# Rework of the first sorting pass: per-quad one-hots, ranks from a biased triangular matmul with scanned totals, and a new pass-one schedule

A Trainium2 kernel in Tile, reviewed for correctness before it was run.

## The reference

~~~python
import numpy as np
def setup_inputs():
    num_nodes, num_edges, dim = 4096, 65536, 128
    src = np.random.randint(0, num_nodes, size=num_edges)
    dst = np.random.randint(0, num_nodes, size=num_edges)
    return {
        "node_features": np.random.randn(num_nodes, dim).astype(np.float32),
        "edge_index_src": src.astype(np.int32),
        "edge_index_dst": dst.astype(np.int32),
    }
def reference(node_features: np.ndarray, edge_index_src: np.ndarray,
              edge_index_dst: np.ndarray) -> np.ndarray:
    num_nodes, dim = node_features.shape
    output = np.zeros((num_nodes, dim), dtype=np.float32)
    for i in range(len(edge_index_src)):
        output[edge_index_dst[i]] += node_features[edge_index_src[i]]
    return output
import numpy as _np_drawn
_drawn = setup_inputs
def setup_inputs():
    _np_drawn.random.seed(219964988)
    return _drawn()
~~~

## The kernel before

This version passed the check below.

~~~python
from contextlib import ExitStack
import concourse.bass as bass
import concourse.tile as tile
from concourse import bass_utils, mybir
from concourse._compat import with_exitstack
from concourse.masks import make_identity, make_lower_triangular
P = 128
F32 = mybir.dt.float32
BF16 = mybir.dt.bfloat16
I32 = mybir.dt.int32
U16 = mybir.dt.uint16
OP = mybir.AluOpType
AX = mybir.AxisListType
NB = 32
NCH = 24
NJ = 22
NH = NCH // 2
NQ = NCH // 4
QH = NQ // 2
CODE0 = 0x2000
ROW0 = P + (CODE0 >> 7)
KG = 8
GROUPS = (4, 8, 8, 4)
GE = 2
GB = 6
@with_exitstack
def kernel_body(
    ctx: ExitStack,
    tc: tile.TileContext,
    node_features: bass.AP,
    edge_index_src: bass.AP,
    edge_index_dst: bass.AP,
    out: bass.AP,
):
    nc = tc.nc
    N, D = node_features.shape
    E = edge_index_src.shape[0]
    T = E // P
    src32 = edge_index_src.tensor.reshape([E]).bitcast(I32)
    dst32 = edge_index_dst.tensor.reshape([E]).bitcast(I32)
    cst = ctx.enter_context(tc.tile_pool(name="cst", bufs=1))
    flagp = ctx.enter_context(tc.tile_pool(name="flagp", bufs=1))
    dram = ctx.enter_context(tc.tile_pool(name="dram", bufs=1, space=bass.MemoryType.DRAM))
    fmax = flagp.tile([P, 8], F32, name="fmax")
    flag_i = flagp.tile([1, 1], I32, name="flag_i")
    x3d = dram.tile([ROW0 + N, 3 * P], BF16, name="x3d")
    ident = cst.tile([P, P], F32, name="ident")
    make_identity(nc, ident[:])
    with ExitStack() as fast:
        fast.enter_context(tc.manual_schedule())
        _fast(fast, tc, node_features, src32, dst32, out, ident, fmax, flag_i, x3d, T)
    over = nc.values_load(flag_i[0:1, 0:1], min_val=0, max_val=1)
    with tc.If(over > 0):
        _general(tc, node_features, edge_index_src, edge_index_dst, out, ident)
def _fast(ctx, tc, X, src32, dst32, out, ident, fmax, flag_i, x3d, T):
    nc = tc.nc
    V, S, G, PE = nc.vector, nc.scalar, nc.gpsimd, nc.tensor
    COPY = mybir.ActivationFunctionType.Copy
    sb1 = ctx.enter_context(tc.tile_pool(name="sb1", bufs=1))
    sb2 = ctx.enter_context(tc.tile_pool(name="sb2", bufs=2))
    xg = ctx.enter_context(tc.tile_pool(name="xg", bufs=GB))
    ps = ctx.enter_context(tc.tile_pool(name="ps", bufs=2, space=bass.MemoryType.PSUM))
    NT = NCH * NJ
    raw = sb1.tile([P, 7 * NT], I32, name="raw", tag="c1")
    rawd = raw[:, :2 * NT].rearrange("p (t w) -> p t w", w=2)
    raws = raw[:, 2 * NT:4 * NT].rearrange("p (t w) -> p t w", w=2)
    blk_i = raw[:, 4 * NT:5 * NT]
    code_i = raw[:, 5 * NT:6 * NT]
    sblk_i = raw[:, 6 * NT:]
    nc.sync.dma_start(out=rawd[:, :T, :], in_=bass.AP(dst32, 0, [[2 * T, P], [2, T], [1, 2]]))
    nc.scalar.dma_start(out=raws[:, :T, :], in_=bass.AP(src32, 0, [[2 * T, P], [2, T], [1, 2]]))
    V.memset(rawd[:, T:, :], 4096)
    V.memset(raws[:, T:, :], 0)
    NX = 4
    BX = NB // NX
    xf = []
    for i in range(NX):
        xf.append(xg.tile([P, BX, P], F32, name="xf", tag="xg"))
        nc.sync.dma_start(out=xf[i][:], in_=X[i * BX * P:(i + 1) * BX * P, :].rearrange(
            "(s p) f -> p s f", p=P))
    identb = sb1.tile([P, P], BF16, name="identb")
    before = sb1.tile([P, P], BF16, name="before")
    ones = sb1.tile([P, P], BF16, name="ones")
    upto = sb1.tile([P, P], BF16, name="upto")
    iota = sb1.tile([P, P], U16, name="iota")
    iotas = sb1.tile([P, P], U16, name="iotas")
    zrow = sb1.tile([P, 3 * P], BF16, name="zrow")
    V.tensor_copy(out=identb[:], in_=ident[:])
    G.memset(ones[:], 1.0)
    G.affine_select(out=before[:], in_=ones[:], pattern=[[1, P]], base=0,
                    channel_multiplier=-1, compare_op=OP.is_gt, fill=0.0)
    G.affine_select(out=upto[:], in_=ones[:], pattern=[[-1, P]], base=0,
                    channel_multiplier=1, compare_op=OP.is_ge, fill=0.0)
    G.iota(iota[:], pattern=[[1, P]], base=0, channel_multiplier=0)
    G.iota(iotas[:], pattern=[[1, P]], base=CODE0 >> 7, channel_multiplier=0)
    psi = ps.tile([P, 2, P // 2], I32, name="psi", tag="psi", bufs=1)
    V.tensor_copy(out=psi[:, 0], in_=iota[:].bitcast(I32))
    V.tensor_copy(out=psi[:, 1], in_=iotas[:].bitcast(I32))
    piota, piotas = psi[:, 0].bitcast(U16), psi[:, 1].bitcast(U16)
    G.memset(zrow[:], 0.0)
    nc.sync.dma_start(out=x3d[:P, :], in_=zrow[:])
    nc.sync.dma_start(out=x3d[P:ROW0, :], in_=zrow[:ROW0 - P, :])
    p2b = [sb1.tile([P, NCH, P], BF16, name=f"p2b{i}") for i in range(2)]
    for t in p2b:
        G.memset(t[:, :NH, 64:], 0.0)
        G.memset(t[:, NH:, :64], 0.0)
    d_lo = rawd[:, :, 0]
    s_lo = raws[:, :, 0]
    kdh = [sb1.tile([P, NJ, NH], BF16, name=f"kd{h}") for h in range(2)]
    kb = sb1.tile([P, NQ, NJ, 4], BF16, name="kb")
    ka = sb1.tile([P, NQ, NJ, 4], U16, name="ka")
    V.tensor_single_scalar(out=blk_i, in_=d_lo, scalar=7, op=OP.logical_shift_right)
    for h in range(2):
        V.tensor_copy(out=kdh[h][:], in_=blk_i.rearrange("p (j c) -> p j c", c=NCH)[
            :, :, h * NH:(h + 1) * NH])
    oh1 = [sb1.tile([P, NJ, QH, NB, 4], BF16, name=f"oh1{h}", tag=f"o{h}") for h in range(2)]
    def oh1s(h):
        for b in range(NB):
            V.tensor_single_scalar(
                out=oh1[h][:].rearrange("p j q b l -> p (j q) b l")[:, :, b, :],
                in_=kdh[h][:].rearrange("p j (q l) -> p (j q) l", l=4),
                scalar=float(b), op=OP.is_equal)
    oh1s(0)
    V.tensor_scalar(out=code_i, in0=s_lo, scalar1=127, scalar2=7,
                    op0=OP.bitwise_and, op1=OP.logical_shift_left)
    V.scalar_tensor_tensor(out=code_i, in0=d_lo, scalar=127, in1=code_i,
                           op0=OP.bitwise_and, op1=OP.bitwise_or)
    V.tensor_single_scalar(out=sblk_i, in_=s_lo, scalar=7, op=OP.logical_shift_right)
    oh1s(1)
    def by_quad(t):
        return t.rearrange("p (j q l) -> p q j l", q=NQ, l=4)
    x3 = sb1.tile([P, NB, 3, P], BF16, name="x3")
    def x_part(i, v):
        part = x3[:, i * BX:(i + 1) * BX, v, :]
        S.activation(out=part, in_=xf[i][:], func=COPY, scale=-1.0)
        if v < 2:
            G.dma_start(out=xf[i][:], in_=part, accum_op=OP.add)
        else:
            at = ROW0 + i * BX * P
            nc.sync.dma_start(
                out=x3d[at:at + BX * P, :].rearrange("(s p) w -> p s w", p=P),
                in_=x3[:, i * BX:(i + 1) * BX, :, :].rearrange("p s v f -> p s (v f)"))
    for i in range(NX):
        x_part(i, 0)
    S.activation(out=kb[:], in_=by_quad(sblk_i), func=COPY, bias=1.0)
    S.activation(out=ka[:], in_=by_quad(code_i), func=COPY, bias=float(CODE0))
    kab = ka[:].bitcast(BF16)
    cum1 = [sb1.tile([P, NJ, QH, NB, 4], BF16, name=f"cum1{h}", tag=f"c{h}") for h in range(2)]
    def flat(t):
        return t[:].rearrange("p j q b l -> p j (q b l)")
    psb1 = ps.tile([P, 512], F32, name="psb1", tag="psA", bufs=3)
    for j in range(NJ):
        PE.matmul(out=psb1[:, :384], lhsT=before[:], rhs=flat(oh1[0])[:, j],
                  start=j == 0, stop=j == NJ - 1)
    S.copy(out=flat(cum1[0])[:, 0], in_=psb1[:, :384])
    def counts():
        c, o = flat(cum1[1]), flat(oh1[1])
        for j in range(NJ):
            psc = ps.tile([P, 512], F32, name="psc", tag="psA", bufs=3)
            todo = [(before, o[:, j])]
            if j >= 1:
                todo.append((ones, o[:, j - 1]))
            if j >= 2:
                todo += [(upto, o[:, j - 2]), (identb, c[:, j - 2])]
            for i, (w, rhs) in enumerate(todo):
                PE.matmul(out=psc[:, :384], lhsT=w[:], rhs=rhs, start=i == 0,
                          stop=i == len(todo) - 1)
            S.copy(out=c[:, j], in_=psc[:, :384])
            yield
    counting = counts()
    v1 = {}
    def spread1(q):
        v1[q] = sb2.tile([P, NJ, 2, NB, 4], BF16, name="v1", tag="t1")
        for k, key in ((0, kab), (1, kb[:])):
            V.tensor_tensor(out=v1[q][:, :, k], in0=oh1[q // QH][:, :, q % QH],
                            in1=key[:, q, :, None, :].to_broadcast([P, NJ, NB, 4]), op=OP.mult)
            yield
    rank1 = [sb1.tile([P, QH, 4, NJ, 2], BF16, name=f"rank1{h}") for h in range(2)]
    HJ = NJ // 2
    def ranks(h):
        for i in range(2):
            js = slice(i * HJ, (i + 1) * HJ)
            V.tensor_tensor(out=cum1[h][:, js], in0=cum1[h][:, js], in1=oh1[h][:, js], op=OP.mult)
            psr = ps.tile([P, 512], F32, name="psr", tag="psA", bufs=3)
            for b in range(NB):
                PE.matmul(out=psr[:, :HJ * NH], lhsT=identb[:],
                          rhs=cum1[h][:, js, :, b, :].rearrange("p j q l -> p (j q) l"),
                          start=b == 0, stop=b == NB - 1)
            for k in range(2):
                S.copy(out=rank1[h][:, :, :, js, k],
                       in_=psr[:, :HJ * NH].rearrange("p (j q l) -> p q l j", q=QH, l=4))
    def place(q):
        at = (q % 2 * QH + q // 2) * 4
        return slice(at, at + 4)
    sa = sb1.tile([P, NCH, NB], BF16, name="sa")
    sbk = sb1.tile([P, NCH, NB], BF16, name="sbk")
    def onehot(dst, keys2, n, m=P, io=None):
        io = (piota if io is None else io)[:, None, :m].to_broadcast([P, n, m])
        V.tensor_tensor(
            out=dst.rearrange("p i (m k) -> p i m k", k=2),
            in0=io.rearrange("p i (m k) -> p i m k", k=2),
            in1=keys2[:, :, None, :].to_broadcast([P, n, m // 2, 2]), op=OP.is_equal)
    def move1(q, meanwhile=lambda: None):
        psm = ps.tile([P, 512], F32, name="psm", tag="misc", bufs=1)
        for l in range(4):
            if l % 2 == 0:
                p1 = sb2.tile([P, 2, NJ, P], BF16, name="p1", tag="t2")
            onehot(p1[:, l % 2], rank1[q // QH][:, q % QH, l], NJ)
            js = [j for j in range(NJ) if j * NCH + q * 4 + l < T]
            for j in js:
                PE.matmul(out=psm[:, l * 64:(l + 1) * 64], lhsT=p1[:, l % 2, j, :],
                          rhs=v1[q][:, j, :, :, l].rearrange("p k b -> p (k b)"),
                          start=j == js[0], stop=j == js[-1])
            if l == 1:
                meanwhile()
        pv = psm[:, :256].rearrange("p (l k b) -> p l k b", l=4, k=2)
        S.copy(out=sa[:, place(q), :], in_=pv[:, :, 0, :])
        S.copy(out=sbk[:, place(q), :], in_=pv[:, :, 1, :])
    gidx = sb1.tile([P, NCH, KG], I32, name="gidx")
    gkey = sb1.tile([P, NCH, KG, 2], U16, name="gkey")
    gslo = sb1.tile([P, NCH, KG], U16, name="gslo")
    def gather_keys(q):
        cs = place(q)
        code = sa[:, cs, :KG].bitcast(U16)
        V.tensor_single_scalar(out=gslo[:, cs, :], in_=code, scalar=7, op=OP.logical_shift_right)
        V.tensor_single_scalar(out=gkey[:, cs, :, :], scalar=127, op=OP.bitwise_and,
                               in_=code[:, :, :, None].to_broadcast([P, 4, KG, 2]))
        V.scalar_tensor_tensor(out=gidx[:, cs, :], in0=sbk[:, cs, :KG], scalar=float(P),
                               in1=gslo[:, cs, :], op0=OP.mult, op1=OP.add)
    rows, psg, done = {}, {}, []
    def gather(d, q):
        t = xg.tile([P, 4, 3 * P], BF16, name="rows", tag="xg")
        for l in range(4):
            G.indirect_dma_start(
                out=t[:, l, :], out_offset=None, in_=x3d[:, :],
                in_offset=bass.IndirectOffsetOnAxis(ap=gidx[:, place(q).start + l, d:d + 1],
                                                    axis=0))
        rows[d, q] = t
    def gather_sum(d, q):
        oh = sb2.tile([P, 4, P], BF16, name="ohg", bufs=6)
        onehot(oh[:], gkey[:, place(q), d, :], 4)
        if q == 0:
            psg[d] = ps.tile([P, 512], F32, name="psg", tag="pso" if d == 1 else "psg",
                             bufs=2 if d == 1 else 1)
        t = rows.pop((d, q))
        for l in range(4):
            PE.matmul(out=psg[d][:, :3 * P], lhsT=oh[:, l, :], rhs=t[:, l, :],
                      start=q == 0 and l == 0, stop=q == NQ - 1 and l == 3)
        if q == NQ - 1:
            done.append((d, psg.pop(d)))
    def finish():
        for d, pso in done:
            res = sb2.tile([P, P], F32, name="res")
            V.tensor_reduce(out=res[:], in_=pso[:, :3 * P].rearrange("p (v f) -> p f v", v=3),
                            op=OP.add, axis=AX.X, negate=True)
            nc.sync.dma_start(out=out[d * P:(d + 1) * P, :], in_=res[:])
        done.clear()
    order = [(d, q) for q in range(NQ) for d in range(GE)]
    order += [(d, q) for d in range(GE, KG) for q in range(NQ)]
    issued, summed, ready = 0, 0, 0
    def issue(n):
        nonlocal issued
        while issued < min(n, ready):
            gather(*order[issued])
            issued += 1
    def add_up(n):
        nonlocal summed
        while summed < min(n, ready):
            issue(summed + GB)
            gather_sum(*order[summed])
            summed += 1
    def serve(q):
        nonlocal ready
        gather_keys(q)
        ready = GE * (q + 1)
        issue(summed + GB)
    def spread(q):
        for _ in spread1(q):
            pass
    spread(0)
    c, o = flat(cum1[0]), flat(oh1[0])
    fill = spread1(1)
    for j in range(1, NJ):
        V.tensor_tensor(out=c[:, j], in0=c[:, j - 1], in1=o[:, j - 1], op=OP.add)
        if j % 8 == 4:
            next(fill, None)
    for j in range(NJ):
        next(counting)
        if j % 4 == 3 and j // 4 < NX:
            x_part(j // 4, 1)
    ranks(0)
    for i in range(NX):
        x_part(i, 2)
    move1(0)
    move1(1, lambda: serve(0))
    spread(2)
    move1(2, lambda: serve(1))
    spread(3)
    ranks(1)
    serve(2)
    spread(4)
    move1(3)
    add_up(1)
    move1(4, lambda: serve(3))
    spread(5)
    add_up(3)
    move1(5, lambda: serve(4))
    for h in range(2):
        V.tensor_reduce(out=fmax[:, h:h + 1],
                        in_=rank1[h][:, :, :, :, 0].rearrange("p q l j -> p (q l) j"),
                        op=OP.max, axis=AX.XY)
    first = [KG + sum(GROUPS[:g]) for g in range(len(GROUPS))]
    keys2 = {}
    def pass2(g):
        d0, gd = first[g], GROUPS[g]
        g4 = gd // 4
        shape = [P, NCH, g4, NB, 4]
        if g == 0:
            both = sb1.tile([P, 2] + shape[1:], BF16, name="vc2", tag="o1")
            v2, cum2 = both[:, 0], both[:, 1]
            oh2 = sb1.tile(shape, BF16, name="oh2", tag="o0")[:]
        else:
            oh2 = sb1.tile(shape, BF16, name="oh2", tag="c0")[:]
            v2 = sb1.tile(shape, BF16, name="v2", tag="c1")[:]
            cum2 = sb1.tile(shape, BF16, name="cum2", tag="o0")[:]
        ds = slice(d0, d0 + gd)
        W = NB * gd
        def flat2(t):
            return t.rearrange("p c i s k -> p c (i s k)")
        for s in range(NB):
            V.tensor_single_scalar(
                out=oh2[:, :, :, s, :], in_=sbk[:, :, ds].rearrange("p c (i k) -> p c i k", k=4),
                scalar=float(s + 1), op=OP.is_equal)
        yield
        psb = ps.tile([P, 512], F32, name="psb", tag="misc", bufs=1)
        for h in range(2):
            for c in range(NH):
                PE.matmul(out=psb[:, h * W:(h + 1) * W], lhsT=before[:],
                          rhs=flat2(oh2)[:, h * NH + c], start=c == 0, stop=c == NH - 1)
        for h in range(2):
            S.copy(out=flat2(cum2)[:, h * NH], in_=psb[:, h * W:(h + 1) * W])
        yield
        for i in range(g4):
            V.tensor_tensor(out=v2[:, :, i], in0=oh2[:, :, i], op=OP.mult,
                            in1=sa[:, :, None, d0 + 4 * i:d0 + 4 * i + 4].to_broadcast(
                                [P, NCH, NB, 4]))
        cums = flat2(cum2).rearrange("p (h c) w -> p h c w", h=2)
        ohs2 = flat2(oh2).rearrange("p (h c) w -> p h c w", h=2)
        for c in range(1, NH):
            V.tensor_tensor(out=cums[:, :, c], in0=cums[:, :, c - 1], in1=ohs2[:, :, c - 1],
                            op=OP.add)
        yield
        yield
        V.tensor_tensor(out=flat2(cum2), in0=flat2(cum2), in1=flat2(oh2), op=OP.mult)
        yield
        psr = ps.tile([P, 512], F32, name="psr2", tag="misc", bufs=1)
        for s in range(NB):
            PE.matmul(out=psr[:, :NCH * gd], lhsT=identb[:],
                      rhs=cum2[:, :, :, s, :].rearrange("p c i k -> p (c i) k"),
                      start=s == 0, stop=s == NB - 1)
        rank2 = sb2.tile([P, gd, NCH, 2], BF16, name="rank2")
        for k in range(2):
            S.copy(out=rank2[:, :, :, k],
                   in_=psr[:, :NCH * gd].rearrange("p (c d) -> p d c", d=gd))
        yield
        pa = sb2.tile([P, gd, NB], BF16, name="pa")
        slo2 = sb2.tile([P, gd, NB, 2], U16, name="slo2")
        dlo2 = sb2.tile([P, gd, NB, 2], U16, name="dlo2")
        keys2[g] = (slo2, dlo2)
        per = 2 if g == 0 else gd
        ps2 = None
        for i in range(0, gd, 2):
            for d in range(i, i + 2):
                for h in range(2):
                    cs = slice(h * NH, (h + 1) * NH)
                    onehot(p2b[d % 2][:, cs, h * 64:h * 64 + 64], rank2[:, d, cs], NH, 64)
            yield
            if i % per == 0:
                ps2 = ps.tile([P, 512], F32, name="ps2", tag="misc", bufs=1)
            for d in range(i, i + 2):
                for c in range(NCH):
                    PE.matmul(out=ps2[:, d % per * NB:(d % per + 1) * NB],
                              lhsT=p2b[d % 2][:, c, :], rhs=v2[:, c, d // 4, :, d % 4],
                              start=c == 0, stop=c == NCH - 1)
            if (i + 2) % per == 0:
                ds = slice(i + 2 - per, i + 2)
                S.copy(out=pa[:, ds], in_=ps2[:, :per * NB].rearrange("p (d s) -> p d s", d=per))
            yield
            if (i + 2) % per == 0:
                pau = pa[:, ds].bitcast(U16).rearrange("p d s -> p (d s)")[:, :, None].to_broadcast(
                    [P, per * NB, 2])
                V.tensor_single_scalar(out=slo2[:, ds].rearrange("p d s k -> p (d s) k"), in_=pau,
                                       scalar=7, op=OP.logical_shift_right)
                V.tensor_single_scalar(out=dlo2[:, ds].rearrange("p d s k -> p (d s) k"), in_=pau,
                                       scalar=127, op=OP.bitwise_and)
        V.tensor_reduce(out=fmax[:, 2 + g:3 + g], in_=rank2[:, :, :, 0], op=OP.max, axis=AX.XY)
    def onehots(g, i):
        oh = sb2.tile([P, 2, NB, P], BF16, name="oh", tag="t2")
        for k, io in ((0, piotas), (1, piota)):
            onehot(oh[:, k], keys2[g][k][:, i], NB, io=io)
        return oh[:, 0], oh[:, 1]
    def blocks(k, oh, a):
        psa = ps.tile([P, 512], F32, name="psa", tag="psA", bufs=3)
        for i in range(4):
            s = k * 4 + i
            PE.matmul(out=psa[:, i * P:(i + 1) * P], lhsT=oh[0][:, s, :], rhs=oh[1][:, s, :],
                      start=True, stop=True)
        S.copy(out=a[:, k * 4:k * 4 + 4, :], in_=psa[:].rearrange("p (s m) -> p s m", s=4))
    def product(k, a, pso):
        for s in range(k * 4, k * 4 + 4):
            PE.matmul(out=pso[:, :3 * P], lhsT=a[:, s, :],
                      rhs=x3[:, s, :, :].rearrange("p v f -> p (v f)"),
                      start=s == 0, stop=s == NB - 1)
    def on(g, n=1):
        for _ in range(n):
            next(gens.get(g, iter(())), None)
    gens = {g: pass2(g) for g in range(len(GROUPS))}
    on(0)
    on(0)
    on(1)
    serve(5)
    on(1)
    on(0, 3)
    on(0)
    on(1)
    add_up(7)
    on(0)
    on(0)
    on(1, 2)
    on(0)
    ready = len(order)
    add_up(9)
    prev = None
    n0 = summed
    slot, slots = 0, sum(GROUPS)
    for g, gd in enumerate(GROUPS):
        for i in range(gd):
            oh = onehots(g, i)
            finish()
            if (g, i) == (0, 0):
                on(0)
                on(0)
            on(g + 1)
            a = sb2.tile([P, NB, P], BF16, name="a", tag="t1")
            pso = ps.tile([P, 512], F32, name="pso", tag="pso")
            for k in range(8):
                blocks(k, oh, a)
                if prev is not None:
                    product(k, prev[1], prev[2])
            if prev is not None:
                done.append((prev[0], prev[2]))
            on(g + 1)
            if g == 0 and i in (1, 2):
                on(g + 1, 2)
            slot += 1
            add_up(n0 + (len(order) - n0) * slot // slots)
            prev = (first[g] + i, a, pso)
        on(g + 1, 99)
    finish()
    for k in range(8):
        product(k, prev[1], prev[2])
    done.append((prev[0], prev[2]))
    finish()
    V.tensor_single_scalar(out=fmax[:, :2], in_=fmax[:, :2], scalar=-64.0, op=OP.add)
    fall = sb1.tile([P, 1], F32, name="fall")
    V.tensor_reduce(out=fall[:], in_=fmax[:, :2 + len(GROUPS)], op=OP.max, axis=AX.X)
    psf = ps.tile([P, 512], F32, name="psf", tag="misc", bufs=1)
    PE.transpose(out=psf[:1, :P], in_=fall[:], identity=ident[:])
    fone = sb1.tile([1, 1], F32, name="fone")
    V.tensor_reduce(out=fone[:], in_=psf[:1, :P], op=OP.max, axis=AX.X)
    V.tensor_single_scalar(out=flag_i[:], in_=fone[:], scalar=63.5, op=OP.is_gt)
def _general(tc, X, edge_src, edge_dst, out, ident):
    nc = tc.nc
    N, D = X.shape
    E = edge_src.shape[0]
    with ExitStack() as ctx:
        sb = ctx.enter_context(tc.tile_pool(name="gsb", bufs=1))
        ps = ctx.enter_context(tc.tile_pool(name="gps", bufs=1, space=bass.MemoryType.PSUM))
        strictL = sb.tile([P, P], F32, name="strictL")
        make_lower_triangular(nc, strictL[:], val=1.0, diag=False)
        zt = sb.tile([P, D], F32, name="zt")
        nc.vector.memset(zt[:], 0.0)
        for i in range(N // P):
            nc.gpsimd.dma_start(out=out[i * P:(i + 1) * P, :], in_=zt[:])
        idx = []
        for name, e in (("src", edge_src), ("dst", edge_dst)):
            h = e.tensor.reshape([E]).bitcast(I32)
            idx.append(bass.AP(h, 0, [[2 * P, E // P], [2, P], [1, 1]]))
        with tc.For_i(0, E // P, 1) as j:
            src_col = sb.tile([P, 1], I32, name="src_col")
            dst_col = sb.tile([P, 1], I32, name="dst_col")
            nc.gpsimd.dma_start(out=src_col[:], in_=idx[0][bass.ds(j, 1)].rearrange("o p w -> (o p) w"))
            nc.gpsimd.dma_start(out=dst_col[:], in_=idx[1][bass.ds(j, 1)].rearrange("o p w -> (o p) w"))
            rows = sb.tile([P, D], F32, name="rows")
            nc.gpsimd.indirect_dma_start(
                out=rows[:], out_offset=None, in_=X[:, :],
                in_offset=bass.IndirectOffsetOnAxis(ap=src_col[:, :1], axis=0))
            dst_f = sb.tile([P, 1], F32, name="dst_f")
            nc.vector.tensor_copy(out=dst_f[:], in_=dst_col[:])
            dst_t = ps.tile([P, P], F32, name="dst_t")
            nc.tensor.transpose(out=dst_t[:], in_=dst_f[:].to_broadcast([P, P]), identity=ident[:])
            dst_row = sb.tile([P, P], F32, name="dst_row")
            nc.vector.tensor_copy(out=dst_row[:], in_=dst_t[:])
            same = sb.tile([P, P], F32, name="same")
            nc.vector.tensor_tensor(out=same[:], in0=dst_f[:].to_broadcast([P, P]),
                                    in1=dst_row[:], op=OP.is_equal)
            earlier = sb.tile([P, P], F32, name="earlier")
            nc.vector.tensor_tensor(out=earlier[:], in0=same[:], in1=strictL[:], op=OP.mult)
            cnt = sb.tile([P, 1], F32, name="cnt")
            nc.vector.tensor_reduce(out=cnt[:], in_=earlier[:], op=OP.add, axis=AX.X)
            first = sb.tile([P, 1], F32, name="first")
            nc.vector.tensor_single_scalar(out=first[:], in_=cnt[:], scalar=0.0, op=OP.is_equal)
            sums = ps.tile([P, D], F32, name="sums")
            nc.tensor.matmul(out=sums[:], lhsT=same[:], rhs=rows[:], start=True, stop=True)
            m = sb.tile([P, D], F32, name="m")
            nc.vector.tensor_copy(out=m[:], in_=sums[:])
            use_f = sb.tile([P, 1], F32, name="use_f")
            nc.vector.tensor_scalar(out=use_f[:], in0=dst_f[:], scalar1=float(-N), scalar2=None,
                                    op0=OP.add)
            nc.vector.tensor_scalar(out=use_f[:], in0=use_f[:], scalar1=first[:, :1],
                                    scalar2=float(N), op0=OP.mult, op1=OP.add)
            use = sb.tile([P, 1], I32, name="use")
            nc.vector.tensor_copy(out=use[:], in_=use_f[:])
            nc.gpsimd.indirect_dma_start(
                out=out[:, :], out_offset=bass.IndirectOffsetOnAxis(ap=use[:, :1], axis=0),
                in_=m[:], in_offset=None, compute_op=OP.add, bounds_check=N - 1,
                oob_is_err=False)
_INS = ['node_features', 'edge_index_src', 'edge_index_dst']
_OUTS = [((4096, 128), 'float32')]
def kernel(**inputs):
    import numpy as _np
    import concourse.bacc as _bacc
    import concourse.tile as _tile
    from concourse import mybir as _mybir
    from concourse.bass_utils import run_bass_kernel_spmd as _run
    nc = _bacc.Bacc("TRN2", target_bir_lowering=False, num_devices=1)
    arrays, args = {}, []
    for name in _INS:
        a = _np.ascontiguousarray(inputs[name])
        if a.dtype.kind in "iu":
            a = a.astype(_np.int64)
        arrays[f"in_{name}_dram"] = a
        args.append(nc.dram_tensor(f"in_{name}_dram", a.shape, _mybir.dt.from_np(a.dtype), kind="ExternalInput").ap())
    for i, (shape, dtype) in enumerate(_OUTS):
        dt = _mybir.dt.from_np(_np.dtype(dtype))
        args.append(nc.dram_tensor(f"out_{i}_dram", shape, dt, kind="ExternalOutput").ap())
    with _tile.TileContext(nc) as tc:
        kernel_body(tc, *args)
    r = _run(nc, [arrays], core_ids=[0])
    got = tuple(r.results[0][f"out_{i}_dram"] for i in range(len(_OUTS)))
    return got[0]
~~~

## The change

The first pass ranks each edge within its chunk and destination block. It now works quad by quad instead of in two halves. A matrix holding 4096 on its diagonal gives rank plus 4096 where the one-hot is set, and a ReLU with bias -4096 removes everything else, so the long Vector cumulative sums and mask multiplies go away. Totals per tile come from one-column matmuls and a `tensor_tensor_scan`, and a broadcast-weight matmul adds them back. Counting, spreading and the bf16 split of the features are interleaved with the moves, using less SBUF.

~~~diff
--- before.py
+++ after.py
@@ -18,8 +18,9 @@
 NQ = NCH // 4
 QH = NQ // 2
 CODE0 = 0x2000
 ROW0 = P + (CODE0 >> 7)
+BIG = 4096.0
 KG = 8
 GROUPS = (4, 8, 8, 4)
 GE = 2
 GB = 6
@@ -40,9 +41,9 @@
     dst32 = edge_index_dst.tensor.reshape([E]).bitcast(I32)
     cst = ctx.enter_context(tc.tile_pool(name="cst", bufs=1))
     flagp = ctx.enter_context(tc.tile_pool(name="flagp", bufs=1))
     dram = ctx.enter_context(tc.tile_pool(name="dram", bufs=1, space=bass.MemoryType.DRAM))
-    fmax = flagp.tile([P, 8], F32, name="fmax")
+    fmax = flagp.tile([P, 16], F32, name="fmax")
     flag_i = flagp.tile([1, 1], I32, name="flag_i")
     x3d = dram.tile([ROW0 + N, 3 * P], BF16, name="x3d")
     ident = cst.tile([P, P], F32, name="ident")
     make_identity(nc, ident[:])
@@ -55,19 +56,19 @@
 def _fast(ctx, tc, X, src32, dst32, out, ident, fmax, flag_i, x3d, T):
     nc = tc.nc
     V, S, G, PE = nc.vector, nc.scalar, nc.gpsimd, nc.tensor
     COPY = mybir.ActivationFunctionType.Copy
+    RELU = mybir.ActivationFunctionType.Relu
     sb1 = ctx.enter_context(tc.tile_pool(name="sb1", bufs=1))
     sb2 = ctx.enter_context(tc.tile_pool(name="sb2", bufs=2))
     xg = ctx.enter_context(tc.tile_pool(name="xg", bufs=GB))
     ps = ctx.enter_context(tc.tile_pool(name="ps", bufs=2, space=bass.MemoryType.PSUM))
     NT = NCH * NJ
-    raw = sb1.tile([P, 7 * NT], I32, name="raw", tag="c1")
+    raw = sb1.tile([P, 5 * NT], I32, name="raw", tag="c1")
     rawd = raw[:, :2 * NT].rearrange("p (t w) -> p t w", w=2)
     raws = raw[:, 2 * NT:4 * NT].rearrange("p (t w) -> p t w", w=2)
-    blk_i = raw[:, 4 * NT:5 * NT]
-    code_i = raw[:, 5 * NT:6 * NT]
-    sblk_i = raw[:, 6 * NT:]
+    code_i = raw[:, 4 * NT:].bitcast(U16)[:, :NT]
+    sblk_i = raw[:, 4 * NT:].bitcast(U16)[:, NT:]
     nc.sync.dma_start(out=rawd[:, :T, :], in_=bass.AP(dst32, 0, [[2 * T, P], [2, T], [1, 2]]))
     nc.scalar.dma_start(out=raws[:, :T, :], in_=bass.AP(src32, 0, [[2 * T, P], [2, T], [1, 2]]))
     V.memset(rawd[:, T:, :], 4096)
     V.memset(raws[:, T:, :], 0)
@@ -80,18 +81,20 @@
             "(s p) f -> p s f", p=P))
     identb = sb1.tile([P, P], BF16, name="identb")
     before = sb1.tile([P, P], BF16, name="before")
     ones = sb1.tile([P, P], BF16, name="ones")
-    upto = sb1.tile([P, P], BF16, name="upto")
+    early = sb1.tile([P, P], BF16, name="early")
+    minus = sb1.tile([P, 1], F32, name="minus")
     iota = sb1.tile([P, P], U16, name="iota")
     iotas = sb1.tile([P, P], U16, name="iotas")
     zrow = sb1.tile([P, 3 * P], BF16, name="zrow")
     V.tensor_copy(out=identb[:], in_=ident[:])
     G.memset(ones[:], 1.0)
     G.affine_select(out=before[:], in_=ones[:], pattern=[[1, P]], base=0,
                     channel_multiplier=-1, compare_op=OP.is_gt, fill=0.0)
-    G.affine_select(out=upto[:], in_=ones[:], pattern=[[-1, P]], base=0,
-                    channel_multiplier=1, compare_op=OP.is_ge, fill=0.0)
+    G.affine_select(out=early[:], in_=before[:], pattern=[[1, P]], base=0,
+                    channel_multiplier=-1, compare_op=OP.not_equal, fill=BIG)
+    G.memset(minus[:], -BIG)
     G.iota(iota[:], pattern=[[1, P]], base=0, channel_multiplier=0)
     G.iota(iotas[:], pattern=[[1, P]], base=CODE0 >> 7, channel_multiplier=0)
     psi = ps.tile([P, 2, P // 2], I32, name="psi", tag="psi", bufs=1)
     V.tensor_copy(out=psi[:, 0], in_=iota[:].bitcast(I32))
@@ -103,33 +106,32 @@
     p2b = [sb1.tile([P, NCH, P], BF16, name=f"p2b{i}") for i in range(2)]
     for t in p2b:
         G.memset(t[:, :NH, 64:], 0.0)
         G.memset(t[:, NH:, :64], 0.0)
-    d_lo = rawd[:, :, 0]
-    s_lo = raws[:, :, 0]
-    kdh = [sb1.tile([P, NJ, NH], BF16, name=f"kd{h}") for h in range(2)]
-    kb = sb1.tile([P, NQ, NJ, 4], BF16, name="kb")
-    ka = sb1.tile([P, NQ, NJ, 4], U16, name="ka")
-    V.tensor_single_scalar(out=blk_i, in_=d_lo, scalar=7, op=OP.logical_shift_right)
-    for h in range(2):
-        V.tensor_copy(out=kdh[h][:], in_=blk_i.rearrange("p (j c) -> p j c", c=NCH)[
-            :, :, h * NH:(h + 1) * NH])
-    oh1 = [sb1.tile([P, NJ, QH, NB, 4], BF16, name=f"oh1{h}", tag=f"o{h}") for h in range(2)]
-    def oh1s(h):
-        for b in range(NB):
-            V.tensor_single_scalar(
-                out=oh1[h][:].rearrange("p j q b l -> p (j q) b l")[:, :, b, :],
-                in_=kdh[h][:].rearrange("p j (q l) -> p (j q) l", l=4),
-                scalar=float(b), op=OP.is_equal)
-    oh1s(0)
-    V.tensor_scalar(out=code_i, in0=s_lo, scalar1=127, scalar2=7,
-                    op0=OP.bitwise_and, op1=OP.logical_shift_left)
-    V.scalar_tensor_tensor(out=code_i, in0=d_lo, scalar=127, in1=code_i,
-                           op0=OP.bitwise_and, op1=OP.bitwise_or)
-    V.tensor_single_scalar(out=sblk_i, in_=s_lo, scalar=7, op=OP.logical_shift_right)
-    oh1s(1)
+    NL = NJ * 4
+    d_lo = raw[:, :2 * NT].bitcast(U16).rearrange("p (t w) -> p t w", w=4)[:, :, 0]
+    s_lo = raw[:, 2 * NT:4 * NT].bitcast(U16).rearrange("p (t w) -> p t w", w=4)[:, :, 0]
+    kd = [sb1.tile([P, NL, 2], U16, name=f"kd{q}") for q in range(NQ)]
+    kb = sb1.tile([P, NQ, NL, 2], BF16, name="kb")
+    ka = sb1.tile([P, NQ, NL, 2], U16, name="ka")
+    kab = ka[:].bitcast(BF16)
     def by_quad(t):
         return t.rearrange("p (j q l) -> p q j l", q=NQ, l=4)
+    def dst_keys(q):
+        V.tensor_single_scalar(
+            out=kd[q][:].rearrange("p (j l) k -> p j l k", l=4),
+            in_=by_quad(d_lo)[:, q, :, :, None].to_broadcast([P, NJ, 4, 2]),
+            scalar=7, op=OP.logical_shift_right)
+    def codes():
+        V.tensor_scalar(out=code_i, in0=s_lo, scalar1=127, scalar2=7,
+                        op0=OP.bitwise_and, op1=OP.logical_shift_left)
+        V.scalar_tensor_tensor(out=code_i, in0=d_lo, scalar=127, in1=code_i,
+                               op0=OP.bitwise_and, op1=OP.bitwise_or)
+        V.tensor_single_scalar(out=sblk_i, in_=s_lo, scalar=7, op=OP.logical_shift_right)
+        for t, v, bias in ((ka, code_i, CODE0), (kb, sblk_i, 1)):
+            for k in range(2):
+                S.activation(out=t[:, :, :, k].rearrange("p q (j l) -> p q j l", l=4),
+                             in_=by_quad(v), func=COPY, bias=float(bias))
     x3 = sb1.tile([P, NB, 3, P], BF16, name="x3")
     def x_part(i, v):
         part = x3[:, i * BX:(i + 1) * BX, v, :]
         S.activation(out=part, in_=xf[i][:], func=COPY, scale=-1.0)
@@ -139,81 +141,82 @@
             at = ROW0 + i * BX * P
             nc.sync.dma_start(
                 out=x3d[at:at + BX * P, :].rearrange("(s p) w -> p s w", p=P),
                 in_=x3[:, i * BX:(i + 1) * BX, :, :].rearrange("p s v f -> p s (v f)"))
-    for i in range(NX):
-        x_part(i, 0)
-    S.activation(out=kb[:], in_=by_quad(sblk_i), func=COPY, bias=1.0)
-    S.activation(out=ka[:], in_=by_quad(code_i), func=COPY, bias=float(CODE0))
-    kab = ka[:].bitcast(BF16)
-    cum1 = [sb1.tile([P, NJ, QH, NB, 4], BF16, name=f"cum1{h}", tag=f"c{h}") for h in range(2)]
-    def flat(t):
-        return t[:].rearrange("p j q b l -> p j (q b l)")
-    psb1 = ps.tile([P, 512], F32, name="psb1", tag="psA", bufs=3)
-    for j in range(NJ):
-        PE.matmul(out=psb1[:, :384], lhsT=before[:], rhs=flat(oh1[0])[:, j],
-                  start=j == 0, stop=j == NJ - 1)
-    S.copy(out=flat(cum1[0])[:, 0], in_=psb1[:, :384])
-    def counts():
-        c, o = flat(cum1[1]), flat(oh1[1])
-        for j in range(NJ):
-            psc = ps.tile([P, 512], F32, name="psc", tag="psA", bufs=3)
-            todo = [(before, o[:, j])]
-            if j >= 1:
-                todo.append((ones, o[:, j - 1]))
-            if j >= 2:
-                todo += [(upto, o[:, j - 2]), (identb, c[:, j - 2])]
-            for i, (w, rhs) in enumerate(todo):
-                PE.matmul(out=psc[:, :384], lhsT=w[:], rhs=rhs, start=i == 0,
-                          stop=i == len(todo) - 1)
-            S.copy(out=c[:, j], in_=psc[:, :384])
-            yield
-    counting = counts()
-    v1 = {}
-    def spread1(q):
-        v1[q] = sb2.tile([P, NJ, 2, NB, 4], BF16, name="v1", tag="t1")
-        for k, key in ((0, kab), (1, kb[:])):
-            V.tensor_tensor(out=v1[q][:, :, k], in0=oh1[q // QH][:, :, q % QH],
-                            in1=key[:, q, :, None, :].to_broadcast([P, NJ, NB, 4]), op=OP.mult)
-            yield
-    rank1 = [sb1.tile([P, QH, 4, NJ, 2], BF16, name=f"rank1{h}") for h in range(2)]
-    HJ = NJ // 2
-    def ranks(h):
-        for i in range(2):
-            js = slice(i * HJ, (i + 1) * HJ)
-            V.tensor_tensor(out=cum1[h][:, js], in0=cum1[h][:, js], in1=oh1[h][:, js], op=OP.mult)
-            psr = ps.tile([P, 512], F32, name="psr", tag="psA", bufs=3)
-            for b in range(NB):
-                PE.matmul(out=psr[:, :HJ * NH], lhsT=identb[:],
-                          rhs=cum1[h][:, js, :, b, :].rearrange("p j q l -> p (j q) l"),
-                          start=b == 0, stop=b == NB - 1)
-            for k in range(2):
-                S.copy(out=rank1[h][:, :, :, js, k],
-                       in_=psr[:, :HJ * NH].rearrange("p (j q l) -> p q l j", q=QH, l=4))
-    def place(q):
-        at = (q % 2 * QH + q // 2) * 4
-        return slice(at, at + 4)
-    sa = sb1.tile([P, NCH, NB], BF16, name="sa")
-    sbk = sb1.tile([P, NCH, NB], BF16, name="sbk")
+    oh1, sums, rank1, v1 = {}, {}, {}, {}
     def onehot(dst, keys2, n, m=P, io=None):
         io = (piota if io is None else io)[:, None, :m].to_broadcast([P, n, m])
         V.tensor_tensor(
             out=dst.rearrange("p i (m k) -> p i m k", k=2),
             in0=io.rearrange("p i (m k) -> p i m k", k=2),
             in1=keys2[:, :, None, :].to_broadcast([P, n, m // 2, 2]), op=OP.is_equal)
-    def move1(q, meanwhile=lambda: None):
+    def oh1q(q):
+        return oh1[q // 2][:, q % 2]
+    def oh1s(q):
+        if q % 2 == 0:
+            oh1[q // 2] = sb1.tile([P, 2, NL, NB], BF16, name="oh1", tag=f"o{q // 2}")
+        onehot(oh1q(q), kd[q][:], NL, NB)
+        pst = ps.tile([P, 512], F32, name="pst", tag="pso")
+        for j in range(NJ):
+            PE.matmul(out=pst[:, j:j + 1],
+                      lhsT=oh1q(q)[:, 4 * j:4 * j + 4, :].rearrange("p l b -> p (l b)"),
+                      rhs=ones[:, :1], start=True, stop=True)
+        sums[q] = pst
+    def scan(q):
+        pst = sums[q]
+        sums[q] = sb2.tile([P, NJ], BF16, name="sums")
+        V.tensor_tensor_scan(out=sums[q][:], data0=ones[:, :NJ], data1=pst[:, :NJ], initial=0.0,
+                             op0=OP.mult, op1=OP.add)
+    def counts(q):
+        cum = sb1.tile([P, NB, NL], BF16, name="cum", tag=f"c{q % 2}")
+        for j0 in range(0, NJ, 4):
+            n = min(4, NJ - j0)
+            psc = ps.tile([P, 512], F32, name="psc", tag="psA", bufs=3)
+            PE.matmul(out=psc[:, :n * P], lhsT=early[:],
+                      rhs=oh1q(q)[:, 4 * j0:4 * (j0 + n), :].rearrange("p t b -> p (t b)"),
+                      start=True, stop=j0 + n == 1)
+            for j in range(max(j0, 1), j0 + n):
+                PE.matmul(out=psc[:, (j - j0) * P:(j - j0 + 1) * P],
+                          lhsT=sums[q][:, j - 1:j].to_broadcast([P, P]), rhs=identb[:],
+                          start=False, stop=j == j0 + n - 1)
+            S.activation(out=cum[:, :, 4 * j0:4 * (j0 + n)], func=RELU, bias=minus[:],
+                         in_=psc[:, :n * P].rearrange("p (t b) -> p b t", b=NB))
+            yield
+        psr = ps.tile([P, 512], F32, name="psr", tag="pso")
+        for b in range(NB):
+            PE.matmul(out=psr[:, :NL], lhsT=identb[:], rhs=cum[:, b, :],
+                      start=b == 0, stop=b == NB - 1)
+        rank1[q] = sb1.tile([P, 4, NJ, 2], BF16, name=f"rank1{q}")
+        for k in range(2):
+            S.copy(out=rank1[q][:, :, :, k], in_=psr[:, :NL].rearrange("p (j l) -> p l j", l=4))
+    def count(q, n=99):
+        for _ in range(n):
+            next(counting[q], None)
+    counting = [counts(q) for q in range(NQ)]
+    def spread1(q):
+        v1[q] = sb2.tile([P, NL, 2, NB], BF16, name="v1", tag="t1")
+        for k, key in ((0, kab), (1, kb[:])):
+            V.tensor_tensor(
+                out=v1[q][:, :, k, :].rearrange("p t (b k) -> p t b k", k=2),
+                in0=oh1q(q).rearrange("p t (b k) -> p t b k", k=2),
+                in1=key[:, q, :, None, :].to_broadcast([P, NL, NB // 2, 2]), op=OP.mult)
+    def place(q):
+        at = (q % 2 * QH + q // 2) * 4
+        return slice(at, at + 4)
+    sa = sb1.tile([P, NCH, NB], BF16, name="sa")
+    sbk = sb1.tile([P, NCH, NB], BF16, name="sbk")
+    def move1(q, meanwhile=lambda i: None):
         psm = ps.tile([P, 512], F32, name="psm", tag="misc", bufs=1)
         for l in range(4):
             if l % 2 == 0:
                 p1 = sb2.tile([P, 2, NJ, P], BF16, name="p1", tag="t2")
-            onehot(p1[:, l % 2], rank1[q // QH][:, q % QH, l], NJ)
-            js = [j for j in range(NJ) if j * NCH + q * 4 + l < T]
-            for j in js:
+            n = len([j for j in range(NJ) if j * NCH + q * 4 + l < T])
+            onehot(p1[:, l % 2, :n], rank1[q][:, l, :n], n)
+            meanwhile(l)
+            for j in range(n):
                 PE.matmul(out=psm[:, l * 64:(l + 1) * 64], lhsT=p1[:, l % 2, j, :],
-                          rhs=v1[q][:, j, :, :, l].rearrange("p k b -> p (k b)"),
-                          start=j == js[0], stop=j == js[-1])
-            if l == 1:
-                meanwhile()
+                          rhs=v1[q][:, 4 * j + l].rearrange("p k b -> p (k b)"),
+                          start=j == 0, stop=j == n - 1)
         pv = psm[:, :256].rearrange("p (l k b) -> p l k b", l=4, k=2)
         S.copy(out=sa[:, place(q), :], in_=pv[:, :, 0, :])
         S.copy(out=sbk[:, place(q), :], in_=pv[:, :, 1, :])
     gidx = sb1.tile([P, NCH, KG], I32, name="gidx")
@@ -276,54 +279,63 @@
         issue(summed + GB)
     def spread(q):
         for _ in spread1(q):
             pass
-    spread(0)
-    c, o = flat(cum1[0]), flat(oh1[0])
-    fill = spread1(1)
-    for j in range(1, NJ):
-        V.tensor_tensor(out=c[:, j], in0=c[:, j - 1], in1=o[:, j - 1], op=OP.add)
-        if j % 8 == 4:
-            next(fill, None)
-    for j in range(NJ):
-        next(counting)
-        if j % 4 == 3 and j // 4 < NX:
-            x_part(j // 4, 1)
-    ranks(0)
-    for i in range(NX):
-        x_part(i, 2)
-    move1(0)
-    move1(1, lambda: serve(0))
-    spread(2)
-    move1(2, lambda: serve(1))
-    spread(3)
-    ranks(1)
-    serve(2)
-    spread(4)
-    move1(3)
-    add_up(1)
-    move1(4, lambda: serve(3))
-    spread(5)
-    add_up(3)
-    move1(5, lambda: serve(4))
-    for h in range(2):
-        V.tensor_reduce(out=fmax[:, h:h + 1],
-                        in_=rank1[h][:, :, :, :, 0].rearrange("p q l j -> p (q l) j"),
-                        op=OP.max, axis=AX.XY)
+    for q in range(3):
+        dst_keys(q)
+    oh1s(0)
+    codes()
+    oh1s(1)
+    x_part(0, 0)
+    scan(0)
+    count(0)
+    x_part(1, 0)
+    for q in range(3, NQ):
+        dst_keys(q)
+    scan(1)
+    oh1s(2)
+    spread1(0)
+    x_part(2, 0)
+    count(1)
+    x_part(3, 0)
+    scan(2)
+    def during(q):
+        def step(l):
+            if q + 2 < NQ:
+                count(q + 2, 2 if l < 3 else 99)
+            if l < NX and q in (0, 1):
+                x_part(l, q + 1)
+        return step
+    for q in range(NQ):
+        move1(q, during(q))
+        if q + 3 < NQ:
+            oh1s(q + 3)
+        if q + 1 < NQ:
+            spread1(q + 1)
+        if q + 3 < NQ:
+            scan(q + 3)
+        if q == 1:
+            serve(0)
+        if 1 <= q < NQ - 1:
+            serve(q)
+        if q >= 3:
+            add_up(2 * q - 5)
+    for q in range(NQ):
+        V.tensor_reduce(out=fmax[:, q:q + 1], in_=rank1[q][:, :, :, 0], op=OP.max, axis=AX.XY)
     first = [KG + sum(GROUPS[:g]) for g in range(len(GROUPS))]
     keys2 = {}
     def pass2(g):
         d0, gd = first[g], GROUPS[g]
         g4 = gd // 4
         shape = [P, NCH, g4, NB, 4]
         if g == 0:
-            both = sb1.tile([P, 2] + shape[1:], BF16, name="vc2", tag="o1")
+            both = sb1.tile([P, 2] + shape[1:], BF16, name="vc2", tag="o0")
             v2, cum2 = both[:, 0], both[:, 1]
-            oh2 = sb1.tile(shape, BF16, name="oh2", tag="o0")[:]
+            oh2 = sb1.tile(shape, BF16, name="oh2", tag="o1")[:]
         else:
             oh2 = sb1.tile(shape, BF16, name="oh2", tag="c0")[:]
             v2 = sb1.tile(shape, BF16, name="v2", tag="c1")[:]
-            cum2 = sb1.tile(shape, BF16, name="cum2", tag="o0")[:]
+            cum2 = sb1.tile(shape, BF16, name="cum2", tag="o1")[:]
         ds = slice(d0, d0 + gd)
         W = NB * gd
         def flat2(t):
             return t.rearrange("p c i s k -> p c (i s k)")
@@ -392,9 +404,9 @@
                 V.tensor_single_scalar(out=slo2[:, ds].rearrange("p d s k -> p (d s) k"), in_=pau,
                                        scalar=7, op=OP.logical_shift_right)
                 V.tensor_single_scalar(out=dlo2[:, ds].rearrange("p d s k -> p (d s) k"), in_=pau,
                                        scalar=127, op=OP.bitwise_and)
-        V.tensor_reduce(out=fmax[:, 2 + g:3 + g], in_=rank2[:, :, :, 0], op=OP.max, axis=AX.XY)
+        V.tensor_reduce(out=fmax[:, NQ + g:NQ + 1 + g], in_=rank2[:, :, :, 0], op=OP.max, axis=AX.XY)
     def onehots(g, i):
         oh = sb2.tile([P, 2, NB, P], BF16, name="oh", tag="t2")
         for k, io in ((0, piotas), (1, piota)):
             onehot(oh[:, k], keys2[g][k][:, i], NB, io=io)
@@ -460,11 +472,11 @@
     for k in range(8):
         product(k, prev[1], prev[2])
     done.append((prev[0], prev[2]))
     finish()
-    V.tensor_single_scalar(out=fmax[:, :2], in_=fmax[:, :2], scalar=-64.0, op=OP.add)
+    V.tensor_single_scalar(out=fmax[:, :NQ], in_=fmax[:, :NQ], scalar=-64.0, op=OP.add)
     fall = sb1.tile([P, 1], F32, name="fall")
-    V.tensor_reduce(out=fall[:], in_=fmax[:, :2 + len(GROUPS)], op=OP.max, axis=AX.X)
+    V.tensor_reduce(out=fall[:], in_=fmax[:, :NQ + len(GROUPS)], op=OP.max, axis=AX.X)
     psf = ps.tile([P, 512], F32, name="psf", tag="misc", bufs=1)
     PE.transpose(out=psf[:1, :P], in_=fall[:], identity=ident[:])
     fone = sb1.tile([1, 1], F32, name="fone")
     V.tensor_reduce(out=fone[:], in_=psf[:1, :P], op=OP.max, axis=AX.X)
~~~

## The check

The check is the build for the chip, then a run in the instruction-level simulator with its race detector on. The run must end, and the outputs must be finite and agree with the reference within bounds. The ways it can end:

A. it passes
B. a data race: two accesses to the same memory (SBUF, PSUM or DRAM) that nothing orders, a PSUM bank conflict among them
C. a semaphore race: a wait that different increments can meet, or an increment or clear that is not ordered with a wait and can change what the wait sees
D. deadlock or hang: instructions wait on each other for ever, whether the build finds the cycle, the simulator stops, or the run times out
E. NaN or inf turns up in an output or on the way
F. wrong values: finite, but they differ from the reference by more than the check allows
G. a read of memory that was never written or still holds another tile's data, or an access out of bounds
H. the build refuses the kernel: no space, an operand or instruction that the hardware rules do not allow, or a check of the builder such as low-precision accumulation
I. the chip stops the program with an error

## The review, before the run

**Rank arithmetic.**
- `early[p,i]` is 1 for i>p, 4096 for i==p and 0 otherwise. The first matmul therefore gives (earlier partitions) + 4096·onehot.
- `sums[q][:, j - 1:j].to_broadcast([P, P])` against `identb` adds the prefix total of column (l b) to every partition. That order matches `"p l b -> p (l b)"` in `oh1s` and `"p (t b)"` in `counts`.
- A chunk holds at most 22·128 = 2816 edges, below 4096. Unset entries go negative and ReLU clears them; set entries give the rank.
- Ranks and totals up to 256 are exact in bf16. Larger ones round monotonically, so the `-64`/`63.5` overflow test still fires.
- Padding has dst 4096, key 32, which matches none of 0..31. Its rank is 0 and its `v1` is 0.
- The new j-major order only permutes entries within a chunk. Pass-two counts do not depend on it.

**PSUM bits.**
- In `psc` one start=True matmul writes up to 512 columns. The start=False matmuls then touch 128-column parts whose bits are set, so they add.
- The last one carries stop. j0 runs 0,4,…,20 with n = 4,4,4,4,4,2, so the bank's group always closes.
- `pst` uses 22 one-column start/stop groups in one bank. Each start clears bits, not data, as `blocks` already relied on.

**PSUM slots.** Banks are psi 1 + psA 3 + misc 1 + psg 1 + pso 2 = 8. The order on `pso` is pst0, pst1, (scan 0) psr0, (scan 1) pst2, psr1, (scan 2) psr2, pst3, and so on to psr5. `psg[1]` follows at q=4. Never more than two are live, and each predecessor's last read comes earlier in the code. `n0` is still 9, so `psg[1]` is finished before the second `pso` is written.

**SBUF slots.**
- `c1`: `raw` is last read by `dst_keys(3..5)` and `codes`, both before `count(1)` writes its `cum`.
- `c0`/`c1`: each `cum` is consumed by its `psr` before the next on that tag.
- `o0`/`o1` are swapped consistently in `pass2`; `oh1[0]` and `oh1[1]` end at `spread1(1)` and `spread1(3)`.
- `sums` has two slots. `sums[2]` follows `count(0)`, and each later one follows the count two back.
- `xg`: `serve(0)` comes after every `x_part(l, 2)`. Six gathers are outstanding at `serve(3)`, and the seventh follows `add_up(1)`.
- Space: the c/o tags drop from 67584 to 60416 bytes. The larger keys add about 3 KiB.

**Generators.** `counts` has six yields. Three calls of 2 take them all, and the l=3 call runs the `psr` tail, so `rank1[q+2]` exists before `move1(q+2)`. `scan(q+2)` always precedes it. `spread1` is no longer a generator, but the old `spread` wrapper is not called.

**Uninitialised reads.** `p1[:, l % 2, :n]` is written and read for the same n (22 for q<2, else 21). `rawd` and `raws` are covered by the DMAs plus the memsets. `fmax` columns 0..9 are all written, and the final reduce reads exactly ten.

**Dtypes and layout.**
- The low uint16 of each int64 is word 0 of 4, and values up to 4096 fit.
- `(s&127)<<7` is at most 16256. With 0x2000 added it is a finite bf16 pattern.
- `code_i` and `sblk_i` occupy disjoint halves of the last NT words.
- The DVE operands have three free dimensions, and onehot keeps one PSUM input.

**Ordering.** Operands are Tile tiles, so accesses to `xf`, `x3d`, `sa`, `gidx` and the PSUM tiles get generated waits. No raw semaphore was added.

**Least trusted place.** `V.tensor_tensor_scan(out=sums[q][:], data0=ones[:, :NJ], data1=pst[:, :NJ], ...)` is new to this kernel. It has mixed bf16/fp32 inputs and a bf16 output under an add. A builder precision check could object. Its operands are otherwise legal: one PSUM input, and 1·state + data gives the inclusive prefix. The Trainium skill's VectorE page gives fp32 internal compute. The broadcast stationary operand has a precedent in the transpose in `_general`.

Chances: A 80%, B 3%, C 1%, D 3%, E 1%, F 3%, G 2%, H 6%, I 1%.

Forecast: A.

## The result

The version passed the check.

## An earlier try

An earlier version of this change produced NaN or inf:

~~~text
NonfiniteError: x3d_65 has 38016 nan elements, 77.34375% of the runs that the gather moves
~~~

From that version to this one:

~~~diff
--- before.py
+++ after.py
@@ -313,7 +313,9 @@
             spread1(q + 1)
         if q + 3 < NQ:
             scan(q + 3)
-        if q < NQ - 1:
+        if q == 1:
+            serve(0)
+        if 1 <= q < NQ - 1:
             serve(q)
         if q >= 3:
             add_up(2 * q - 5)
~~~

## Why

**The gather table, decided by the earlier try.** `serve` leads to `gather`, which reads `in_=x3d[:, :]`. The feature rows of `x3d` are written only in the third split, `x_part(i, 2)`; before that, only the `zrow` DMAs have written it, below `ROW0`. In the new schedule `during(q)` calls `x_part(l, q + 1)` for q 0 and 1, so all four third splits sit inside `move1(1, ...)`, one for each l.

The earlier version called `serve(0)` at the end of trip q=0, before any of them in code order. A read placed before its write gets no wait for that write, so the gather met memory that was never written. The tool text agrees: 38016 NaN elements are 99 rows of 384, and 99 of 128 is 77.34375%. The remaining 29 rows fit empty slots, whose code and block are both 0, so `gidx` is 0 and points into the zeroed rows.

The present text, `if q == 1: serve(0)` followed by `if 1 <= q < NQ - 1: serve(q)`, puts the first gather after `move1(1, ...)` returns. All four `x3d` writes are then earlier in code, and Tile's generated waits make the gather follow them. Between the two versions only these lines differ, so the pair of runs settles this place.

**The gather slots.** The `xf` tiles and `rows` share tag `xg` with six buffers. `serve(0)` to `serve(2)` issue six gathers after the last read of `xf`. At `serve(3)`, `issue(summed + GB)` still allows six. `add_up(1)` consumes the first before `serve(4)` issues the seventh.

**The rank arithmetic.** `early` holds 4096 on its diagonal and `minus` holds -4096. A set entry leaves its rank; an unset entry is at most 2816 - 4096, which the ReLU removes. 4096 is exact in bf16. A constant such as 4097 would round to 4096 in `early` but not in the fp32 `minus`, and every positive rank up to 256 would fall by one (not run). Totals up to 256 are exact in `sums`; larger ones belong to ranks beyond the overflow limit.

**The accumulation in `psc`.** One matmul with `start=True` covers all n·128 columns, and the prefix matmuls follow with `start=False`. The Trainium skill, "PSUM — Partial Sum Buffer", says a first-flag matmul clears the written-bits of the whole bank in the quadrants it writes, and that a later unflagged one adds where a bit is set. The opening matmul sets every bit the later ones need. On a chip, a `start=True` on a prefix matmul would overwrite the one-hot part in its columns (not run).

**Slots that are reused.** `raw` on tag `c1` is last read by `dst_keys(3)` to `dst_keys(5)` and `codes()`, all ahead of `count(1)`, which first writes the next `c1` tile. On tag `pso`, two slots serve `pst`, `psr` and later `psg[1]`. The last `psr` is in the l=3 call of `move1(3, ...)`, and `psg[1]` starts only under `add_up(3)` in trip q=4.

**The generator count.** `counts` has six yields. Three calls of `count(q + 2, 2)` use them, and the l=3 call with 99 runs the tail that writes `rank1`, before `move1(q + 2)` reads it.

**Not settled.** No run leaves out the biased matmul, the scan or the new tags, so beyond the pass of the whole kernel these rest on reading. If `flag_i` comes out 1, `_general` rewrites `out`; the result does not say which branch produced the compared values. Ranks that were too large could therefore have been covered by the fallback.

## On a chip

The Trainium skill, "DMA: Bandwidth & Descriptors", says that being on the same queue or engine does not order a DMA behind one whose bytes it reads, so on a chip the gathers depend on the generated wait for the full completion of the `x3d` writes; the simulator passed with that wait, but no chip run is shown. Nothing shown says what unwritten DRAM holds on a chip, so the earlier try's misplaced gather might not appear as NaN there.

## The review in hindsight

The forecast was right. The step that decided it is "`serve(0)` comes after every `x_part(l, 2)`", which is exactly the order the earlier try lacked.

There is a real flaw in how it was used. The review offers that order as a reason why the `xg` slots are free. Its "Uninitialised reads" section covers `p1`, `raw` and `fmax` but not `x3d`, a buffer whose fill the new schedule moved later. Listing the writers of `x3d` (`zrow` and `x_part(i, 2)`) against its reader would have made the point directly.

The review also says the overflow test still fires, without noting that a raised flag hands the output to `_general`, so a correct result would not by itself vouch for the new ranks. The place it trusted least, `tensor_tensor_scan`, was accepted by the build.

## What to carry to other kernels

When a change interleaves work that used to be finished up front, list for each DRAM table every write and the first read, and place them by loop trip in the new code order. A generated wait makes a read follow the writes that come before it in the code, not those that come after; a read that moved ahead of its producer is ordered consistently and can still read unwritten memory. Where a fallback can rewrite the output, a matching result does not prove the fast path.
